# A change to a kernel

A Trainium2 kernel in raw Bass for eight cores. Each change is traced through the code before it is run; then its result is given, and at the end why.

## The inputs

From the reference program:

~~~python
D_MODEL = 1024
BATCH = 16
SEQ = 256
DEPTH = 1
DEC_BATCH = 8
DEC_SEQ = 1024
PAST_LEN = 512
GRID_W = 64
N_DIFF_HEADS = 6
DIFF_HEAD_DIM = 64
DIFF_V_DIM = 2 * DIFF_HEAD_DIM
N_FOURIER_HEADS = 4
FOURIER_HEAD_DIM = 64
D_FOURIER = N_FOURIER_HEADS * FOURIER_HEAD_DIM
D_ATTN = N_DIFF_HEADS * DIFF_V_DIM
D_MIX = D_FOURIER + D_ATTN
D_QK = N_DIFF_HEADS * 2 * DIFF_HEAD_DIM
D_IN = D_FOURIER + 2 * D_QK + D_ATTN
D_FF = 2816
CONV_W = 3
ROPE_THETA = 10000.0
EPS = 1e-6
Q_BLOCK = 128
def setup_inputs(seed: int = 0) -> dict:
    key = jax.random.key(seed)
    ks = jax.random.split(key, 26)
    f32 = jnp.float32
    def nrm(k, shape, s):
        return jax.random.normal(k, shape, f32) * s
    return {
        'x_prompt': nrm(ks[0], (BATCH, SEQ, D_MODEL), 1.0),
        'x_sample': nrm(ks[1], (DEC_BATCH, DEC_SEQ, D_MODEL), 1.0),
        'cache_k': nrm(ks[2], (DEC_BATCH, DEPTH, N_DIFF_HEADS, PAST_LEN, 2, DIFF_HEAD_DIM), 1.0),
        'cache_v': nrm(ks[3], (DEC_BATCH, DEPTH, N_DIFF_HEADS, PAST_LEN, DIFF_V_DIM), 1.0),
        'c': nrm(ks[4], (DEC_BATCH, D_MODEL), 1.0),
        'c_ctx': nrm(ks[5], (D_MODEL,), 1.0),
        'norm1_g': 1.0 + nrm(ks[6], (DEPTH, D_MODEL), 0.02),
        'norm2_g': 1.0 + nrm(ks[7], (DEPTH, D_MODEL), 0.02),
        'w_ada': nrm(ks[8], (DEPTH, D_MODEL, 6 * D_MODEL), 0.5 * D_MODEL ** -0.5),
        'b_ada': nrm(ks[9], (DEPTH, 6 * D_MODEL), 0.02),
        'w_in': nrm(ks[10], (DEPTH, D_MODEL, D_IN), D_MODEL ** -0.5),
        'q_norm_g': 1.0 + nrm(ks[11], (DEPTH, DIFF_HEAD_DIM), 0.02),
        'k_norm_g': 1.0 + nrm(ks[12], (DEPTH, DIFF_HEAD_DIM), 0.02),
        'lam_q1': nrm(ks[13], (DEPTH, DIFF_HEAD_DIM), 0.1),
        'lam_k1': nrm(ks[14], (DEPTH, DIFF_HEAD_DIM), 0.1),
        'lam_q2': nrm(ks[15], (DEPTH, DIFF_HEAD_DIM), 0.1),
        'lam_k2': nrm(ks[16], (DEPTH, DIFF_HEAD_DIM), 0.1),
        'subln_g': 1.0 + nrm(ks[17], (DEPTH, DIFF_V_DIM), 0.02),
        'w_out': nrm(ks[18], (DEPTH, D_MIX, D_MODEL), D_MIX ** -0.5),
        'w_gate': nrm(ks[19], (DEPTH, D_MODEL, D_FF), D_MODEL ** -0.5),
        'w_up': nrm(ks[20], (DEPTH, D_MODEL, D_FF), D_MODEL ** -0.5),
        'conv_w': nrm(ks[21], (DEPTH, CONV_W, D_FF), CONV_W ** -0.5),
        'conv_b': nrm(ks[22], (DEPTH, D_FF), 0.02),
        'w_down': nrm(ks[23], (DEPTH, D_FF, D_MODEL), D_FF ** -0.5),
    }
~~~

## The kernel

This version passes the check below. Parts that the changes do not touch are left out, as marked.

~~~python
import numpy as np
import ml_dtypes
import concourse.bass as bass
import concourse.mybir as mybir
from concourse.bass_utils import run_bass_kernel_spmd
from contextlib import ExitStack
F32 = mybir.dt.float32
BF16 = mybir.dt.bfloat16
AF = mybir.ActivationFunctionType
ALU = mybir.AluOpType
D = 1024
H = 6
DFF = 2816
NFC = DFF // 128
# ... lines 15 to 17 left out
NTOK = 1536
NV = 171
V_BADA, V_N1, V_N2, V_CS, V_CC, V_CW, V_CB, V_QG, V_KG, V_SG = 0, 48, 56, 64, 72, 80, 146, 168, 169, 170
def build_nc():
    nc = bass.Bass("TRN2", target_bir_lowering=False)
    def din(name, shape, dt=F32):
        return nc.dram_tensor(name, list(shape), dt, kind="ExternalInput").ap()
    def dout(name, shape, dt=F32):
        return nc.dram_tensor(name, list(shape), dt, kind="ExternalOutput").ap()
# ... lines 27 to 31 left out
    w_ada = din("w_ada", [24, 128, 8, 256])
# ... lines 33 to 46 left out
    with es:
# ... lines 48 to 51 left out
        ps_all = es.enter_context(nc.psum_tensor("ps_all", [128, 4096], F32))
        def bank(i, n=512, off=0):
            return ps_all[:, i * 512 + off: i * 512 + off + n]
        vec = sb("vec", [128, NV])
        cbf = sb("cbf", [128, 4, 128], BF16)
        blk64, ones_bf, ident, perm = cbf[:, 0, :], cbf[:, 1, :], cbf[:, 2, :], cbf[:, 3, :]
        mods = sb("mods", [128, 6, 8, 2])
        G1 = sb("G1", [128, 8, 2])
        G2 = sb("G2", [128, 8, 2])
        sT = sb("sT", [128, 8, 2], BF16)
        lam_t = sb("lam_t", [128, 8])
        lamb = sb("lamb", [128, 256])
        epsc = sb("epsc", [128, 1])
        tmp16 = sb("tmp16", [128, 3, 16])
        dftc = sb("dftc", [128, 256], BF16)[:]
# ... lines 67 to 73 stand in the diff
            for s_ in shape[1:]:
                n *= s_
            if dt == F32:
                assert off + 4 * n <= ARENA_BYTES
                ap = arena[:, off // 4: off // 4 + n]
            else:
                assert off + 2 * n <= ARENA_BYTES
                ap = arena[:, off // 4: off // 4 + n // 2].bitcast(BF16)
            if len(shape) == 3:
                ap = ap.rearrange("p (a b) -> p a b", a=shape[1])
            elif len(shape) == 4:
                ap = ap.rearrange("p (a b c) -> p a b c", a=shape[1], b=shape[2])
            return ap
        x = [carve(b * 16384, [128, 8, 512]) for b in range(3)]
        hT = carve(49152, [128, 8, NTOK], BF16)
        mixT = hT
        wa0 = [carve(R0 + q * 4096, [128, 8, 256], BF16) for q in range(8)]
# ... lines 91 to 97 stand in the diff
        xfT = carve(R0 + 55584, [128, 2, NTOK], BF16)
        win_slots = [carve(R0 + 61728 + i * 8192, [128, 8, 512], BF16) for i in range(3)]
        sq_r = [carve(R0 + 86304 + i * 1024, [128, 512], BF16) for i in range(2)]
        qnb_r = [carve(R0 + 88352 + i * 1024, [128, 512], BF16) for i in range(2)]
        ln_r = [carve(R0 + 90400 + i * 2048, [128, 512]) for i in range(2)]
        qn_r = [carve(R0 + 94496 + i * 2048, [128, 512]) for i in range(2)]
        t1_r = [carve(R0 + 98592 + i * 2048, [128, 512]) for i in range(2)]
        ropeT = carve(R0 + 102688, [128, 2, 1024])
        cosT, sinT = ropeT[:, 0, :], ropeT[:, 1, :]
        vst_r = [carve(R0 + 113024 + i * 3072, [128, 768]) for i in range(2)]
        kst_r = [carve(R0 + 119168 + i * 2048, [128, 512]) for i in range(2)]
        kT_cache = carve(R0 + 123264, [128, 6, 512], BF16)
        V_cache = carve(R0 + 61728, [128, 4, 6, 130], BF16)
# ... lines 111 to 115 left out
        OS = [carve(oS + i * 4128, [128, 8, 129]) for i in range(2)]
# ... lines 117 to 128 left out
        rs = [carve(oS + i * 128 + 96, [128, 4]) for i in range(2)]
        tsc = [carve(oS + i * 128 + 112, [128, 4]) for i in range(2)]
# ... lines 131 to 142 stand in the diff
        wd = [carve(R0 + o_, [128, NFC, 128], BF16) for o_ in wd_off]
        neglam = lam_t[:, 5:6]
        sgs = lam_t[:, 6:7]
        d_vec, d_cbf, d_lamb = [sem("d_" + n) for n in ("vec", "cbf", "lamb")]
        d_x = [sem("d_x%d" % i) for i in range(3)]
        d_wa0 = [sem("d_wa0_%d" % i) for i in range(8)]
        d_wa1 = [sem("d_wa1_%d" % i) for i in range(4)]
        d_win = [sem("d_win%d" % i) for i in range(3)]
        d_rope, d_dftc, d_dftp, d_dfts, d_vc, d_wout, d_ck = [
            sem("d_" + n) for n in ("rope", "dftc", "dftp", "dfts", "vc", "wout", "ck")]
# ... lines 153 to 160 left out
        ada_mm = sem("ada_mm")
        ada_ev = sem("ada_ev")
        s_G = sem("s_G")
# ... lines 164 to 190 left out
        f2_mm = sem("f2_mm")
# ... lines 192 to 195 left out
        av_mm = sem("av_mm")
# ... lines 197 to 211 left out
        f_ok = sem("f_ok")
        op_mm = sem("op_mm")
        x1_ok = sem("x1_ok")
        sq2_ok = sem("sq2_ok")
        ss2_mm = sem("ss2_mm")
        ln2_ok = sem("ln2_ok")
        rs2_ok = sem("rs2_ok")
        xn2_ok = sem("xn2_ok")
        h2_d = sem("h2_d")
        h2_a = sem("h2_a")
        g_mm = sem("g_mm")
        u_mm = sem("u_mm")
        t1_a = sem("t1_a")
# ... lines 225 to 229 left out
        order = [(m, b) for b in range(3) for m in range(4)] + [(m, b) for m in range(4, 14) for b in range(3)]
        order = [mb for mb in order if mb[0] < 2] + [mb for mb in order if mb[0] >= 2]
# ... lines 232 to 239 stand in the diff
        def rope_no(u):
            return sum(1 for x_ in range(6, u) if order[x_][1] < 2)
# ... lines 242 to 248 left out
        groups = []
        for hh in range(H):
            groups.append(("s", hh, 0))
            groups.append(("p", hh, 1024))
        for hh in range(H):
            groups.append(("s", hh, 512))
        NG = len(groups)
        aun = []
        for gi, (kind, hh, q0) in enumerate(groups):
# ... lines 258 to 260 left out
        NA = len(aun)
        pairs = [(0, 1), (2, 3)]
        av_at = []
        end_step = [0] * NG
        u_next = 0
        while u_next < NA:
            t = len(av_at)
            here = []
            while u_next < NA and u_next <= t - 2 and len(here) < (2 if t - u_next > 2 else 1):
                gi, ti, first, last = aun[u_next]
                if first and gi > 0 and t < end_step[gi - 1] + 2:
                    break
                if last:
                    end_step[gi] = t
                here.append(u_next)
                u_next += 1
# ... lines 277 to 288 stand in the diff
                return kT_own[:, hh, 1024 + 256 * p_ + ti * 128: 1024 + 256 * p_ + (ti + 1) * 128]
            if ti >= 8:
                return kT_cache[:, hh, (ti - 8) * 128:(ti - 7) * 128]
            return kT_own[:, hh, ti * 128:(ti + 1) * 128]
        def v_tile(g, ti, qb):
            kind, hh, q0 = groups[g]
            if kind == "p":
# ... lines 296 to 308 left out
        def pe_program(h):
            def ada_part(j, slots, landed, done, bk):
                for qq in range(4):
                    h.wait_ge(landed[qq], done)
                    for c2 in range(2):
                        c = 2 * qq + c2
                        for k in range(8):
                            ins = h.matmul(bank(bk, 2, 2 * c), slots[qq][:, k, c2 * 128:(c2 + 1) * 128], sT[:, k, :], start=(k == 0), stop=(k == 7))
                    ins.then_inc(ada_mm, 1)
            def sumsq1(b):
                h.wait_ge(sq1_ok, 2 * b + 2)
                for k in range(8):
                    ins = h.matmul(bank(b), ones_bf, sq1[:, k, :], start=(k == 0), stop=(k == 7))
                ins.then_inc(ss1_mm, 1)
# ... lines 323 to 329 left out
            for t in range(NU + 4):
# ... lines 331 to 348 left out
                step = units[t]
                if step[0] == "q":
                    m, b, u = step[1:]
# ... lines 352 to 360 left out
                        h.wait_ge(qn_ok, u - 8)
                    for k in range(8):
# ... lines 363 to 378 stand in the diff
                    h.wait_ge(v_eva, i - 1)
                    h.wait_ge(v_evd, i - 1)
                for k in range(8):
                    h.matmul(bank(B6, 256), hT[:, k, i * 128:(i + 1) * 128], win_slots[0][:, k, 256:512], start=(k == 0), stop=(k == 7))
                for k in range(8):
                    ins = h.matmul(bank(B7), hT[:, k, i * 128:(i + 1) * 128], win_slots[1][:, k, :], start=(k == 0), stop=(k == 7))
                ins.then_inc(v_mm, 1)
# ... lines 386 to 388 left out
            for i in range(12):
# ... lines 390 to 396 left out
                for fc in range(2):
                    ins = h.matmul(bank(i % 4, 256, fc * 256), xfT[:, fc, i * 128:(i + 1) * 128], dftc, start=True, stop=True)
                ins.then_inc(fu_mm, 1)
# ... lines 400 to 402 left out
            for n, (fc, tiles, table, ns, tok0, c0, ncol) in enumerate(f2):
# ... lines 404 to 410 left out
                for jl, j in enumerate(tiles):
                    for cs in range(2):
                        ins = h.matmul(bank(n % 4, ncol), u_tok[:, j, fc * 256 + cs * 128: fc * 256 + cs * 128 + 128],
# ... lines 414 to 423 stand in the diff
            def scores(t):
                g, ti, first, last = aun[t]
                kind, hh, q0 = groups[g]
# ... lines 427 to 429 left out
                halves = [(0, 0, 512)] if kind == "s" else [(0, 0, 256), (1, 256, 256)]
                for p_, c0, n in halves:
                    kt = k_tile(g, ti, p_)
                    q = qT[:, hh, q0 + c0:q0 + c0 + n]
                    h.matmul(bank(pr[0], n, c0), kt[0:64, :], q[0:64, :], start=True, stop=True)
                    ins = h.matmul(bank(pr[1], n, c0), kt[64:128, :], q[64:128, :], start=True, stop=True)
                ins.then_inc(qk_mm, 1)
            def weighted_values(u):
                g, ti, first, last = aun[u]
                E = E_r[u % NE]
                h.wait_ge(e_ok, u + 1)
                for r in range(8):
# ... lines 442 to 444 left out
                    ins = h.matmul(o_region(r), E[:, r // 4, qb * 128:(qb + 1) * 128], v_tile(g, ti, qb),
                                   start=first and r % 3 == 0, stop=last, skip_group_check=True)
                    if last and r in (2, 5):
                        ins.then_inc(o_mm, 1)
                ins.then_inc(av_mm, 1)
# ... lines 450 to 452 left out
            h.wait_ge(f2_eva, 4)
            h.wait_ge(f2_evd, 4)
# ... lines 455 to 496 stand in the diff
                        h.wait_ge(uT_ok, 3 * (f - 2) + b + 2)
                for k in range(8):
# ... lines 499 to 518 stand in the diff
                for b in range(3):
                    up_block(f, b)
            for j in range(24):
# ... lines 522 to 527 left out
                for f in range(NFC):
# ... lines 529 to 532 left out
                    ins = h.matmul(bank(down_bank(j)), wd[d_][:, f, :], uT[:, f, b * 512:(b + 1) * 512], start=(f == 0), stop=(f == NFC - 1))
                ins.then_inc(dn_mm, 1)
        def down_bank(j):
            return (6 * NFC + j) % 8
        def act_program(h):
            cond = vec[:, V_CS:V_CS + 16]
            h.wait_ge(d_vec, 16)
            h.activation(out=tmp16[:, 0, :], in_=cond, func=AF.Exp, scale=-1.0).then_inc(s_cexp, 1)
            h.wait_ge(s_eps, 1)
            def rstd_of(b):
                h.wait_ge(ss1_mm, b + 1)
                h.activation(out=rstd1[b], in_=bank(b), func=AF.Ln, scale=1.0 / D, bias=epsc[:]).then_inc(ln1_ok, 1)
                h.wait_ge(ln1_ok, b + 1)
                h.activation(out=rstd1[b], in_=rstd1[b], func=AF.Exp, scale=-0.5).then_inc(rs1_ok, 1)
            def h_odd(b):
                cnd = 0 if b < 2 else 1
                h.wait_ge(xn_ok, b + 1)
                if b == 0:
                    h.wait_ge(s_G, 1)
                    h.wait_ge(ada_ev, 2)
                for k in range(5, 8):
                    h.activation(out=hT[:, k, b * 512:(b + 1) * 512], in_=xn[b][:, k, :], func=AF.Identity,
                                 scale=G1[:, k, cnd:cnd + 1], bias=mods[:, 0, k, cnd:cnd + 1]).then_inc(h_a, 1)
# ... lines 556 to 566 left out
            for t in range(NU + 4):
                c_ = q_unit(t - 2)
                if c_ and c_[0] >= 2:
# ... lines 570 to 577 left out
                    h.activation(out=ln_r[r], in_=ln_r[r], func=AF.Exp, scale=-0.5).then_inc(rs_ok, 1)
                s_ = q_unit(t - 1)
                if s_:
# ... lines 581 to 584 left out
                    else:
# ... lines 586 to 588 left out
                        h.activation(out=sq_r[u % 2], in_=bank(u % 3), func=AF.Square).then_inc(sq_ok, 1)
# ... lines 590 to 613 left out
                h.activation(out=u_tok[:, i, :], in_=bank(i % 4), func=AF.Copy).then_inc(fu_eva, 1)
            for n, (fc, tiles, table, ns, tok0, c0, ncol) in enumerate(f2):
# ... lines 616 to 621 stand in the diff
                h.wait_ge(qk_mm, t + 1)
                if t >= NE:
                    h.wait_ge(av_mm, t - NE + 1)
                h.activation(out=E.rearrange("p c n -> p (c n)"), in_=ps_all[:, pr[0] * 512: pr[0] * 512 + 1024],
                             func=AF.Exp, scale=0.125).then_inc(e_ok, 1)
                for g in range(NG):
                    if ln_at[g] == t:
                        h.wait_ge(f_vv, g + 1)
# ... lines 630 to 659 stand in the diff
                w1 = vec[:, V_CW + 22 + f:V_CW + 22 + f + 1]
# ... lines 661 to 667 stand in the diff
                h.wait_ge(g_mm, 3 * f + 3)
                h.activation(out=t1[:, 1024:1536], in_=bank(ffn_bank(f, 2)), func=AF.Identity, scale=w1, bias=cb).then_inc(t1_a, 1)
                h.wait_ge(cv_ok, 4 * f + 4)
                h.activation(out=t1, in_=t1, func=AF.Silu).then_inc(si_ok, 1)
        def dve_program(h):
            cond = vec[:, V_CS:V_CS + 16]
            h.memset(epsc[:], EPS).then_inc(s_eps, 1)
            h.wait_ge(s_cexp, 1)
            h.tensor_scalar(out=tmp16[:, 1, :], in0=tmp16[:, 0, :], scalar1=1.0, scalar2=None, op0=ALU.add).then_inc(s_pre, 1)
# ... lines 677 to 679 left out
            h.tensor_tensor(out=sT[:].rearrange("p k c -> p c k"), in0=cond.rearrange("p (c k) -> p c k", c=2),
                            in1=tmp16[:, 2, :].rearrange("p (c k) -> p c k", c=2), op=ALU.mult).then_inc(s_pre, 1)
# ... lines 682 to 684 left out
            h.tensor_tensor(out=lamjunk[:].rearrange("p (a b) -> p a b", a=2), in0=lv[:, :, 0, :], in1=lv[:, :, 1, :], op=ALU.mult).then_inc(s_pre, 1)
            h.wait_ge(s_pre, 4)
            h.tensor_reduce(out=lam_t[:, 0:2], in_=lamjunk[:].rearrange("p (a b) -> p a b", a=2), axis=mybir.AxisListType.X, op=ALU.add).then_inc(s_pre, 1)
            h.wait_ge(s_cexp, 2)
            h.tensor_tensor(out=lam_t[:, 4:5], in0=lam_t[:, 2:3], in1=lam_t[:, 3:4], op=ALU.subtract).then_inc(s_pre, 1)
            h.wait_ge(s_pre, 6)
            h.tensor_scalar(out=lam_t[:, 5:6], in0=lam_t[:, 4:5], scalar1=LAM_INIT, scalar2=-1.0, op0=ALU.add, op1=ALU.mult).then_inc(s_pre, 1)
# ... lines 692 to 698 stand in the diff
                h.wait_ge(ada_ev, evicted)
                h.scalar_tensor_tensor(out=Gm[:], in0=mods[:, j, :, :], scalar=1.0, in1=vec[:, vcol:vcol + 8].unsqueeze(2).to_broadcast([128, 8, 2]),
                                       op0=ALU.add, op1=ALU.mult).then_inc(s_G, 1)
            def xn_of(b):
                h.wait_ge(rs1_ok, b + 1)
                h.tensor_tensor(out=xn[b], in0=x[b], in1=rstd1[b].unsqueeze(1).to_broadcast([128, 8, 512]), op=ALU.mult).then_inc(xn_ok, 1)
            def h_even(b):
                cnd = 0 if b < 2 else 1
                h.wait_ge(xn_ok, b + 1)
                for k in range(5):
                    h.tensor_scalar(out=hT[:, k, b * 512:(b + 1) * 512], in0=xn[b][:, k, :], scalar1=G1[:, k, cnd:cnd + 1],
                                    scalar2=mods[:, 0, k, cnd:cnd + 1], op0=ALU.mult, op1=ALU.add).then_inc(h_d, 1)
# ... lines 711 to 714 left out
            h.wait_ge(s_G, 1)
            h.wait_ge(ada_ev, 2)
# ... lines 717 to 722 left out
            for t in range(NU + 4):
                d = q_unit(t - 4)
                if d and d[0] >= 2 and d[1] < 2:
# ... lines 726 to 732 left out
                    h.tensor_tensor(out=qn_r[r], in0=bank(5), in1=sinT[:, b * 512:(b + 1) * 512], op=ALU.mult).then_inc(t2_ok, 1)
                    h.wait_ge(t2_ok, w + 1)
                    h.tensor_tensor(out=dst[:, hh, b * 512:(b + 1) * 512], in0=t1_r[r], in1=qn_r[r], op=ALU.add).then_inc(qk_ok, 1)
                c_ = q_unit(t - 2)
                if c_ and c_[0] >= 2:
                    m, b, u = c_
                    r = u % 2
                    gcol = vec[:, V_QG:V_QG + 1] if m < 8 else vec[:, V_KG:V_KG + 1]
                    h.wait_ge(rs_ok, u - 5)
                    if b == 2 and m < 8:
                        h.scalar_tensor_tensor(out=qT[:, m - 2, 1024:1536], in0=bank(u % 3), scalar=gcol, in1=ln_r[r], op0=ALU.mult, op1=ALU.mult).then_inc(qn_ok, 1)
                    elif b == 2:
# ... lines 745 to 747 left out
                        h.scalar_tensor_tensor(out=kst_r[m % 2], in0=bank(u % 3), scalar=gcol, in1=ln_r[r], op0=ALU.mult, op1=ALU.mult).then_inc(qn_ok, 1)
                    else:
                        w = rope_no(u)
                        if rope_before(u) > 0:
                            h.wait_ge(qk_ok, rope_before(u))
# ... lines 753 to 761 stand in the diff
                h.wait_ge(v_mm, i + 1)
                if i < 8:
                    h.tensor_copy(out=V_own[:, i, 2:6, 0:128], in_=bank(B7).rearrange("p (h d) -> p h d", d=128)).then_inc(v_evd, 1)
                else:
# ... lines 766 to 769 left out
                    h.wait_ge(v_evd, i + 1)
# ... lines 771 to 777 stand in the diff
            for n, (fc, tiles, table, ns, tok0, c0, ncol) in enumerate(f2):
# ... lines 779 to 785 stand in the diff
                of = o.rearrange("p r d -> p (r d)")
                h.wait_ge(o_mm, 2 * g + 1)
                h.tensor_copy(out=of[:, 0:387], in_=bank(4, 387)).then_inc(o_ev, 1)
                h.wait_ge(o_mm, 2 * g + 2)
                h.tensor_copy(out=of[:, 387:774], in_=bank(5, 387)).then_inc(o_ev, 1)
                h.wait_ge(av_mm, u_last + 1)
# ... lines 792 to 797 stand in the diff
                h.tensor_tensor(out=rsq[s_], in0=rz[s_][:, 0:4], in1=rz[s_][:, 0:4], op=ALU.mult).then_inc(f_rsq, 1)
                h.wait_ge(f_rho, g + 1)
# ... lines 800 to 805 stand in the diff
                h.tensor_reduce(out=ssq[s_], in_=wsq, axis=mybir.AxisListType.X, op=ALU.add).then_inc(f_ss, 1)
                h.wait_ge(f_ss, g + 1)
                h.wait_ge(f_rsq, g + 1)
                h.tensor_tensor(out=vv[s_], in0=ssq[s_], in1=rsq[s_], op=ALU.mult).then_inc(f_vv, 1)
            def scaled(g):
                s_ = g % 2
                h.wait_ge(f_rs, g + 1)
                h.tensor_tensor(out=tsc[s_], in0=rs[s_], in1=rz[s_][:, 0:4], op=ALU.mult).then_inc(f_t, 1)
                h.wait_ge(f_t, g + 1)
                h.tensor_tensor(out=on_r[s_], in0=w_r[s_], in1=tsc[s_].unsqueeze(2).to_broadcast([128, 4, 128]), op=ALU.mult).then_inc(f_on, 1)
            def to_mix(g):
# ... lines 817 to 852 stand in the diff
                w0 = vec[:, V_CW + f:V_CW + f + 1]
                w2 = vec[:, V_CW + 44 + f:V_CW + 44 + f + 1]
# ... lines 855 to 859 left out
                h.scalar_tensor_tensor(out=t1[:, 1:1024], in0=gs[:, 0:1023], scalar=w0, in1=t1[:, 1:1024], op0=ALU.mult, op1=ALU.add).then_inc(cv_ok, 1)
                h.scalar_tensor_tensor(out=taps(t1, 1, 256), in0=gp[:, :, 0:255], scalar=w0, in1=taps(t1, 1, 256), op0=ALU.mult, op1=ALU.add).then_inc(cv_ok, 1)
                h.wait_ge(cv_ok, 4 * f + 1)
                h.scalar_tensor_tensor(out=t1[:, 0:1023], in0=gs[:, 1:1024], scalar=w2, in1=t1[:, 0:1023], op0=ALU.mult, op1=ALU.add).then_inc(cv_ok, 1)
                h.wait_ge(cv_ok, 4 * f + 2)
# ... lines 865 to 871 stand in the diff
                cnd = 0 if b < 2 else 1
                h.wait_ge(dn_mm, j + 1)
# ... lines 874 to 886 stand in the diff
                h.dma_start(out=win_slots[g % 3], in_=w_in[g]).then_inc(d_win[g % 3], 16)
            for qq in range(4):
                h.dma_start(out=wa0[qq], in_=w_ada[4 + qq]).then_inc(d_wa0[qq], 16)
            for qq in range(4):
                h.dma_start(out=wa0[4 + qq], in_=w_ada[qq]).then_inc(d_wa0[4 + qq], 16)
# ... lines 892 to 915 stand in the diff
                h.dma_start(out=wg_r[f % NGU], in_=w_gate[f]).then_inc(d_gu[f % NGU], 16)
                h.dma_start(out=wu_r[f % NGU], in_=w_up[f]).then_inc(d_gu[f % NGU], 16)
            h.wait_ge(f_ok, NG)
            for f in range(NGU):
                load_gu(f)
            h.wait_ge(op_mm, 24)
# ... lines 922 to 925 left out
            for d_, f in ((2, 17), (3, 19), (4, 20), (5, 21)):
                h.wait_ge(u_mm, 3 * f + 3)
# ... lines 928 to 931 left out
        def sp_program(h):
            h.dma_start(out=vec[:], in_=vecT).then_inc(d_vec, 16)
# ... lines 934 to 973 left out
def _consts():
    bf = ml_dtypes.bfloat16
    blk = np.zeros((128, 128), np.float32)
# ... lines 977 to 1064 left out
~~~

## The check

Each version is built for the chip and then run in the instruction-level simulator with its race detector on. The run must end, and the outputs must be finite and agree with the reference within bounds. A version can fail by a data race, a semaphore race, a deadlock, NaN or inf, wrong values, a read of memory that it has not written, or a refusal by the build. The simulator fills memory that was never written with NaN and refuses most reads of bytes that still belong to an earlier tile.

## Change 1, to the kernel above

~~~diff
--- before.py
+++ after.py
@@ -67,7 +67,7 @@
         dftp = sb("dftp", [128, 2, 512], BF16)[:]
         lamjunk = sb("lamjunk", [128, 128])
         R0 = 73728
-        ARENA_BYTES = R0 + 129408
+        ARENA_BYTES = R0 + 131456
         arena = sb("arena", [128, ARENA_BYTES // 4])
         def carve(off, shape, dt=F32):
             n = 1
@@ -91,7 +91,6 @@
         sq1 = carve(R0 + 53248, [128, 8, 512], BF16)
         xn = [carve(R0 + o_, [128, 8, 512]) for o_ in (36864, 86304, 102688)]
         rstd1 = [carve(R0 + 119072 + b * 2048, [128, 512]) for b in range(3)]
-        wa1 = [carve(R0 + q * 4096, [128, 8, 256], BF16) for q in range(4)]
         V_own = carve(R0, [128, 12, 6, 130], BF16)
         qT = carve(R0 + 18720, [128, 6, NTOK], BF16)
         kT_own = carve(R0 + 37152, [128, 6, NTOK], BF16)
@@ -131,12 +130,16 @@
         oS += 256
         assert oS <= R0 + 104736
         wout = carve(R0 + 104736, [128, 8, D], BF16)
+        wa1 = [carve(R0 + o_, [128, 8, 256], BF16) for o_ in (113024, 117120, 104736, 108832)]
+        sq2e = [carve(R0 + o_, [128, 512], BF16) for o_ in [12480 + k * 1024 for k in range(6)] + [55584, 56608]]
+        rstd2e = [carve(R0 + 57632 + i * 2048, [128, 512]) for i in range(2)]
+        xn2e = [carve(R0 + o_, [128, 512]) for o_ in (121120, 129408)]
         uT = carve(R0, [128, NFC, NTOK], BF16)
         NGU = 6
         wg_r = [carve(R0 + 67584 + i * 4096, [128, 8, 128], BF16) for i in range(NGU)]
         wu_r = [carve(R0 + 67584 + i * 4096 + 2048, [128, 8, 128], BF16) for i in range(NGU)]
         sq2 = [carve(R0 + 92160 + i * 1024, [128, 512], BF16) for i in range(3)]
-        rstd2 = [carve(R0 + 95232 + i * 2048, [128, 512]) for i in range(2)]
+        rstd2 = rstd2e + [carve(R0 + 95232, [128, 512])]
         xn2 = [carve(R0 + 99328 + i * 2048, [128, 512]) for i in range(2)]
         t1f = [carve(R0 + 104448 + i * 6144, [128, NTOK]) for i in range(2)]
         wd_off = [116736, 122368, 67584 + 16896, 67584, 67584 + 5632, 67584 + 11264, 116736, 122368]
@@ -232,8 +235,6 @@
         units = []
         for u, (m, b) in enumerate(order):
             units.append(("q", m, b, u))
-            if (m, b) in ((5, 2), (7, 2), (9, 2), (11, 2)):
-                units.append(("ada", 2 + (m - 5) // 2))
         NU = len(units)
         def q_unit(i):
             return units[i][1:] if 0 <= i < NU and units[i][0] == "q" else None
@@ -277,12 +278,51 @@
             assert u_next >= min(t, NA) - NE + 2
             av_at.append(here)
         NSTEP = len(av_at)
-        LN_AFTER, TR_AFTER = 5, 9
+        LN_AFTER, TR_AFTER = 7, 11
         ln_at = [min(end_step[g] + LN_AFTER, NA - 1) for g in range(NG)]
-        tr_at = [end_step[g] + TR_AFTER for g in range(NG)]
+        tr_step, ada_step, op_step, ss_step = [0] * NG, [0] * 16, [0] * 16, [0] * 2
+        b7_users = []
+        mix_of = {2: [g for g in range(NG) if groups[g][0] == "p"][-1], 0: [g for g in range(NG) if groups[g][2] == 0][-1]}
+        n_tr, n_ada, n_op, t = 0, 0, 0, 0
+        b7_next = 0
+        while n_tr < NG or n_op < 18:
+            if t >= b7_next:
+                blk = 2 if n_op < 9 else 0
+                if n_tr < NG and t >= end_step[n_tr] + TR_AFTER:
+                    tr_step[n_tr] = t
+                    b7_users.append(("tr", n_tr))
+                    n_tr += 1
+                    b7_next = t + 2
+                elif n_ada < 16 and t >= 4 + 5 * n_ada:
+                    ada_step[n_ada] = t
+                    b7_users.append(("ada", n_ada))
+                    n_ada += 1
+                    b7_next = t + 2
+                elif n_op < 18 and n_ada == 16 and n_tr > mix_of[blk] and t >= tr_step[mix_of[blk]] + 2:
+                    if n_op % 9 == 8 and t < op_step[n_op - n_op // 9 - 1] + 5:
+                        t += 1
+                        continue
+                    if n_op % 9 == 8:
+                        ss_step[n_op // 9] = t
+                        b7_users.append(("ss", n_op // 9))
+                    else:
+                        op_step[n_op - n_op // 9] = t
+                        b7_users.append(("op", n_op - n_op // 9))
+                    b7_next = t + (5 if n_op % 9 == 8 else 3)
+                    n_op += 1
+            t += 1
+        b7_before = {b7_users[i]: b7_users[i - 1] for i in range(1, len(b7_users))}
+        ATT_STEPS = max(NSTEP, t + 3)
+        blocks = (2, 0, 1)
         fin_order = sorted([(end_step[g] + 0.5, "ev", g) for g in range(NG)]
+                           + [(end_step[g] + 0.6, "w", g) for g in range(NG)]
+                           + [(end_step[g] + 4.7, "sq", g) for g in range(NG)]
                            + [(end_step[g] + LN_AFTER + 1.5, "on", g) for g in range(NG)]
-                           + [(end_step[g] + TR_AFTER + 0.5, "mix", g) for g in range(NG)])
+                           + [(tr_step[g] + 0.5, "mix", g) for g in range(NG)]
+                           + [(ada_step[n] + 0.5, "ada", n) for n in range(16)]
+                           + [(ada_step[15] + 0.6, "g2", 0)]
+                           + [(op_step[j] + 2.5, "x1", j) for j in range(16)]
+                           + [(ss_step[0] + 5.5 + 1.5 * k, "h2", k) for k in range(8)])
         def k_tile(g, ti, p_):
             kind, hh, q0 = groups[g]
             if kind == "p":
@@ -363,16 +403,10 @@
                         ins = h.matmul(bank(u % 3), win_slots[g % 3][:, k, mc * 128:(mc + 1) * 128], hT[:, k, b * 512:(b + 1) * 512],
                                        start=(k == 0), stop=(k == 7))
                     ins.then_inc(pj_mm, 1)
-                else:
-                    j = step[1]
-                    h.wait_ge(ada_ev, j - 1 if j > 2 else 2)
-                    ada_part(j, wa1, d_wa1, 16 * (j - 1), 6 + j % 2)
             h.wait_ge(d_win[0], 32)
             h.wait_ge(d_win[1], 32)
             for i in range(12):
                 B6, B7 = (6, 7) if i % 2 == 0 else (3, 4)
-                if i == 0:
-                    h.wait_ge(ada_ev, 6)
                 if i == 1:
                     h.wait_ge(ln_ok, 36)
                 if i >= 2:
@@ -414,10 +448,44 @@
                                        table[:, jl, cs * ns + c0: cs * ns + c0 + ncol], start=(idx == 0), stop=(idx == 2 * len(tiles) - 1))
                         idx += 1
                 ins.then_inc(f2_mm, 1)
+            def bank7_free(user):
+                kind, n = b7_before.get(user, ("none", 0))
+                if kind == "tr":
+                    h.wait_ge(f_ok, n + 1)
+                if kind == "ada":
+                    h.wait_ge(ada_ev, 2 + n + 1)
+                if kind == "op":
+                    h.wait_ge(x1_ok, n + 1)
+                if kind == "ss":
+                    h.wait_ge(ln2_ok, n + 1)
+            def ada_quarter(n):
+                bank7_free(("ada", n))
+                h.wait_ge(d_wa1[n % 4], 16 * (n // 4 + 1))
+                for c2 in range(2):
+                    for k in range(8):
+                        ins = h.matmul(bank(7, 2, 2 * c2), wa1[n % 4][:, k, c2 * 128:(c2 + 1) * 128], sT[:, k, :], start=(k == 0), stop=(k == 7))
+                ins.then_inc(ada_mm, 1)
+            def out_proj(j, part):
+                b, m = blocks[j // 8], j % 8
+                if part == 0:
+                    bank7_free(("op", j))
+                    h.wait_ge(f_ok, mix_of[b] + 1)
+                    h.wait_ge(d_wout, 16)
+                for k in ((0, 1, 2), (3, 4, 5), (6, 7))[part]:
+                    ins = h.matmul(bank(7), wout[:, k, m * 128:(m + 1) * 128], mixT[:, k, b * 512:(b + 1) * 512], start=(k == 0), stop=(k == 7))
+                if part == 2:
+                    ins.then_inc(op_mm, 1)
+            def sumsq2_all(i, part):
+                if part == 0:
+                    bank7_free(("ss", i))
+                    h.wait_ge(sq2_ok, 8 * i + 8)
+                for k in ((0, 1, 2), (3, 4, 5), (6, 7))[part]:
+                    ins = h.matmul(bank(7), ones_bf, sq2e[k], start=(k == 0), stop=(k == 7))
+                if part == 2:
+                    ins.then_inc(ss2_mm, 1)
             def transposes(g):
                 h.wait_ge(f_on, g + 1)
-                if g > 0:
-                    h.wait_ge(f_ok, g)
+                bank7_free(("tr", g))
                 for qb in range(4):
                     ins = h.matmul(bank(7, 128, qb * 128), on_r[g % 2][:, qb, :], ident, start=True, stop=True)
                 ins.then_inc(f_tr, 1)
@@ -455,42 +523,42 @@
             h.wait_ge(v_cast, 4)
             h.wait_ge(s_ones, 2)
             h.wait_ge(d_vc, 16)
-            for t in range(max(NSTEP, tr_at[-1] + 1)):
+            for t in range(ATT_STEPS):
                 if t < NA:
                     scores(t)
                 if t < NSTEP:
                     for u in av_at[t]:
                         weighted_values(u)
-                for g in range(NG):
-                    if tr_at[g] == t:
-                        transposes(g)
-            def sumsq2(j):
-                h.wait_ge(sq2_ok, j + 1)
-                if j % 8 == 0 and j >= 16:
-                    h.wait_ge(ln2_ok, j // 8 - 1)
-                h.matmul(bank(4 + (j // 8) % 2), ones_bf, sq2[j % 3], start=(j % 8 == 0), stop=(j % 8 == 7)).then_inc(ss2_mm, 1)
+                if t in tr_step:
+                    transposes(tr_step.index(t))
+                if t in ada_step:
+                    ada_quarter(ada_step.index(t))
+                for part in range(3):
+                    if t - part in op_step:
+                        out_proj(op_step.index(t - part), part)
+                    if t - part in ss_step:
+                        sumsq2_all(ss_step.index(t - part), part)
+            def sumsq2(m):
+                h.wait_ge(sq2_ok, 16 + m + 1)
+                h.matmul(bank(6), ones_bf, sq2[m % 3], start=(m == 0), stop=(m == 7)).then_inc(ss2_mm, 1)
             h.wait_ge(f_ok, NG)
             h.wait_ge(e_ok, NA)
-            h.wait_ge(d_wout, 16)
-            for j in range(24):
-                b, m = j // 8, j % 8
-                if j >= 4:
-                    h.wait_ge(x1_ok, j - 3)
+            h.wait_ge(ln2_ok, 2)
+            for m in range(8):
+                if m >= 3:
+                    h.wait_ge(x1_ok, 16 + m - 2)
                 for k in range(8):
-                    ins = h.matmul(bank(j % 4), wout[:, k, m * 128:(m + 1) * 128], mixT[:, k, b * 512:(b + 1) * 512],
+                    ins = h.matmul(bank((1, 4, 7)[m % 3]), wout[:, k, m * 128:(m + 1) * 128], mixT[:, k, 512:1024],
                                    start=(k == 0), stop=(k == 7))
                 ins.then_inc(op_mm, 1)
-                if j >= 2:
-                    sumsq2(j - 2)
-            sumsq2(22)
-            sumsq2(23)
+                if m >= 2:
+                    sumsq2(m - 2)
             def gate_block(f, b):
                 h.wait_ge(d_gu[f % NGU], 32 * (f // NGU + 1))
                 if f == 0:
-                    h.wait_ge(h2_d, 4 * b + 4)
-                    h.wait_ge(h2_a, 4 * b + 4)
-                    h.wait_ge(x1_ok, 24)
-                    h.wait_ge(ln2_ok, 3 if b == 2 else 1)
+                    h.wait_ge(h2_d, (12, 16, 8)[b])
+                    if b < 2:
+                        h.wait_ge(h2_a, 4 * b + 4)
                 else:
                     h.wait_ge(cv_ok, 4 * f)
                     if b < 2 and f >= 2:
@@ -499,20 +567,20 @@
                     ins = h.matmul(bank(ffn_bank(f, b)), wg_r[f % NGU][:, k, :], hT[:, k, b * 512:(b + 1) * 512], start=(k == 0), stop=(k == 7))
                 ins.then_inc(g_mm, 1)
             def up_block(f, b):
-                if f == 0:
-                    h.wait_ge(ln2_ok, 2 if b < 2 else 3)
-                elif b == 2:
+                if f > 0 and b == 2:
                     h.wait_ge(uT_ok, 3 * (f - 1) + 1)
                 for k in range(8):
                     ins = h.matmul(bank(ffn_bank(f, 3 + b)), wu_r[f % NGU][:, k, :], hT[:, k, b * 512:(b + 1) * 512], start=(k == 0), stop=(k == 7))
                 ins.then_inc(u_mm, 1)
+            gate_block(0, 2)
+            sumsq2(6)
+            up_block(0, 2)
+            sumsq2(7)
             gate_block(0, 0)
+            up_block(0, 0)
+            h.wait_ge(x1_ok, 24)
             gate_block(0, 1)
-            h.wait_ge(ln2_ok, 3)
-            up_block(0, 0)
             up_block(0, 1)
-            gate_block(0, 2)
-            up_block(0, 2)
             for f in range(1, NFC):
                 for b in range(3):
                     gate_block(f, b)
@@ -616,6 +684,11 @@
                 if n % 2 == 1:
                     h.wait_ge(f2_mm, n + 1)
                     h.activation(out=mixT[:, fc, tok0 + c0: tok0 + c0 + ncol], in_=bank(n % 4, ncol), func=AF.Copy).then_inc(f2_eva, 1)
+            def rstd_of_block(i):
+                h.wait_ge(ss2_mm, (1, 2, 10)[i])
+                h.activation(out=rstd2[i], in_=bank((7, 7, 6)[i]), func=AF.Ln, scale=1.0 / D, bias=epsc[:]).then_inc(ln2_ok, 1)
+                h.wait_ge(ln2_ok, i + 1)
+                h.activation(out=rstd2[i], in_=rstd2[i], func=AF.Exp, scale=-0.5).then_inc(rs2_ok, 1)
             for t in range(NA):
                 E = E_r[t % NE]
                 pr = pairs[t % 2]
@@ -630,30 +703,22 @@
                         h.activation(out=rs[g % 2], in_=vv[g % 2], func=AF.Ln, scale=1.0 / 128, bias=epsc[:]).then_inc(f_ln, 1)
                         h.wait_ge(f_ln, g + 1)
                         h.activation(out=rs[g % 2], in_=rs[g % 2], func=AF.Exp, scale=-0.5).then_inc(f_rs, 1)
-            def norm2(b):
-                cnd = 0 if b < 2 else 1
-                h.wait_ge(ss2_mm, 8 * b + 8)
-                if b == 2:
-                    h.wait_ge(xn2_ok, 8)
-                h.activation(out=rstd2[b % 2], in_=bank(4 + b % 2), func=AF.Ln, scale=1.0 / D, bias=epsc[:]).then_inc(ln2_ok, 1)
-                h.wait_ge(ln2_ok, b + 1)
-                h.activation(out=rstd2[b % 2], in_=rstd2[b % 2], func=AF.Exp, scale=-0.5).then_inc(rs2_ok, 1)
-            def h2_odd(b, k):
-                cnd = 0 if b < 2 else 1
-                h.wait_ge(xn2_ok, 8 * b + k + 1)
+                if t == ss_step[0] + 2:
+                    rstd_of_block(0)
+            def h2_odd(i, k):
+                b = blocks[i]
+                h.wait_ge(xn2_ok, 8 * i + k + 1)
                 h.activation(out=hT[:, k, b * 512:(b + 1) * 512], in_=xn2[k % 2], func=AF.Identity,
-                             scale=G2[:, k, cnd:cnd + 1], bias=mods[:, 3, k, cnd:cnd + 1]).then_inc(h2_a, 1)
-            for j in range(24):
-                b, m = j // 8, j % 8
-                h.wait_ge(x1_ok, j + 1)
-                if j >= 3:
-                    h.wait_ge(ss2_mm, j - 2)
-                h.activation(out=sq2[j % 3], in_=x[b][:, m, :], func=AF.Square).then_inc(sq2_ok, 1)
-                if b > 0 and m == 2:
-                    norm2(b - 1)
-                if b > 0 and m >= 4:
-                    h2_odd(b - 1, 2 * (m - 4) + 1)
-            norm2(2)
+                             scale=G2[:, k, 0:1], bias=mods[:, 3, k, 0:1]).then_inc(h2_a, 1)
+            rstd_of_block(1)
+            for m in range(8):
+                h.wait_ge(x1_ok, 16 + m + 1)
+                if m >= 3:
+                    h.wait_ge(ss2_mm, 2 + m - 2)
+                h.activation(out=sq2[m % 3], in_=x[1][:, m, :], func=AF.Square).then_inc(sq2_ok, 1)
+                if m % 2 == 1:
+                    h2_odd(1, m)
+            rstd_of_block(2)
             for k in range(1, 8, 2):
                 h2_odd(2, k)
             for f in range(NFC):
@@ -661,7 +726,7 @@
                 cb = vec[:, V_CB + f:V_CB + f + 1]
                 t1 = t1f[f % 2]
                 g0 = ffn_bank(f, 0)
-                h.wait_ge(g_mm, 3 * f + 2)
+                h.wait_ge(g_mm, 3 * f + 2 if f else 3)
                 if f >= 2:
                     h.wait_ge(uT_ok, 3 * (f - 1))
                 h.activation(out=t1[:, 0:1024], in_=ps_all[:, g0 * 512:g0 * 512 + 1024], func=AF.Identity, scale=w1, bias=cb).then_inc(t1_a, 1)
@@ -692,7 +757,7 @@
             h.tensor_scalar(out=lam_t[:, 6:7], in0=vec[:, V_SG:V_SG + 1], scalar1=1.0 - LAM_INIT, scalar2=None, op0=ALU.mult).then_inc(s_pre, 1)
             def ada_mods(g, j):
                 h.wait_ge(ada_mm, 4 * g + 4)
-                bk = (6, 7)[g] if g < 2 else 6 + j % 2
+                bk = 6 + g
                 h.tensor_tensor(out=mods[:, j, :, :], in0=bank(bk, 16).rearrange("p (c t) -> p c t", t=2),
                                 in1=vec[:, V_BADA + j * 8:V_BADA + j * 8 + 8].unsqueeze(2).to_broadcast([128, 8, 2]), op=ALU.add).then_inc(ada_ev, 1)
             def scale_of(Gm, j, vcol, evicted):
@@ -753,9 +818,6 @@
                         h.scalar_tensor_tensor(out=qn_r[r], in0=bank(u % 3), scalar=gcol, in1=ln_r[r], op0=ALU.mult, op1=ALU.mult).then_inc(qn_ok, 1)
                         h.wait_ge(qn_ok, u - 5)
                         h.tensor_tensor(out=t1_r[r], in0=qn_r[r], in1=cosT[:, b * 512:(b + 1) * 512], op=ALU.mult).then_inc(t1_ok, 1)
-                if t < NU and units[t][0] == "ada":
-                    ada_mods(units[t][1], units[t][1])
-            h.wait_ge(ada_ev, 6)
             h.memset(V_own[:, :, :, 128:129], 1.0).then_inc(s_ones, 1)
             for i in range(12):
                 B7 = 7 if i % 2 == 0 else 4
@@ -771,7 +833,6 @@
                     h.wait_ge(v_eva, i + 1)
                     h.tensor_copy(out=V_own[:, i, :, 0:128], in_=vst.rearrange("p (h d) -> p h d", d=128)).then_inc(v_cast, 1)
             h.memset(V_cache[:, :, :, 128:129], 1.0).then_inc(s_ones, 1)
-            scale_of(G2, 4, V_N2, 6)
             for i in range(1, 12, 2):
                 h.wait_ge(fu_mm, i + 1)
                 h.tensor_copy(out=u_tok[:, i, :], in_=bank(i % 4)).then_inc(fu_evd, 1)
@@ -779,7 +840,7 @@
                 if n % 2 == 0:
                     h.wait_ge(f2_mm, n + 1)
                     h.tensor_copy(out=mixT[:, fc, tok0 + c0: tok0 + c0 + ncol], in_=bank(n % 4, ncol)).then_inc(f2_evd, 1)
-            def evict_and_norm(g):
+            def evict(g):
                 s_ = g % 2
                 u_last = max(u for u in range(NA) if aun[u][0] == g)
                 o = OS[s_]
@@ -792,6 +853,9 @@
                 h.tensor_copy(out=of[:, 774:1032], in_=bank(6, 258)).then_inc(o_ev, 1)
                 h.wait_ge(o_ev, 3 * g + 3)
                 h.reciprocal(out=rz[s_].unsqueeze(2), in_=o[:, :, 128:129]).then_inc(f_rz, 1)
+            def combine(g):
+                s_ = g % 2
+                o = OS[s_]
                 h.wait_ge(f_rz, g + 1)
                 h.scalar_tensor_tensor(out=rho[s_].unsqueeze(2), in0=o[:, 0:4, 128:129], scalar=neglam, in1=rz[s_][:, 4:8].unsqueeze(2),
                                        op0=ALU.mult, op1=ALU.mult).then_inc(f_rho, 1)
@@ -800,6 +864,8 @@
                 for qb in range(4):
                     h.scalar_tensor_tensor(out=w_r[s_][:, qb, :], in0=o[:, 4 + qb, 0:128], scalar=rho[s_][:, qb:qb + 1], in1=o[:, qb, 0:128],
                                            op0=ALU.mult, op1=ALU.add).then_inc(f_w, 1)
+            def sum_of_squares(g):
+                s_ = g % 2
                 h.wait_ge(f_w, 4 * g + 4)
                 h.tensor_tensor(out=wsq, in0=w_r[s_], in1=w_r[s_], op=ALU.mult).then_inc(f_sq, 1)
                 h.wait_ge(f_sq, g + 1)
@@ -817,36 +883,56 @@
                 kind, hh, q0 = groups[g]
                 h.wait_ge(f_tr, g + 1)
                 h.tensor_scalar(out=mixT[:, 2 + hh, q0:q0 + 512], in0=bank(7), scalar1=sgs, scalar2=None, op0=ALU.mult).then_inc(f_ok, 1)
+            def ada_quarter_mods(n):
+                j, c0 = 2 + n // 4, 2 * (n % 4)
+                h.wait_ge(ada_mm, 8 + n + 1)
+                h.tensor_tensor(out=mods[:, j, c0:c0 + 2, :], in0=bank(7, 4).rearrange("p (c t) -> p c t", t=2),
+                                in1=vec[:, V_BADA + j * 8 + c0:V_BADA + j * 8 + c0 + 2].unsqueeze(2).to_broadcast([128, 2, 2]), op=ALU.add).then_inc(ada_ev, 1)
+            def residual(j, src_):
+                b, m = blocks[j // 8], j % 8
+                cnd = 0 if b < 2 else 1
+                h.wait_ge(op_mm, j + 1)
+                if j == 0:
+                    h.wait_ge(s_G, 2)
+                h.scalar_tensor_tensor(out=x[b][:, m, :], in0=src_, scalar=mods[:, 2, m, cnd:cnd + 1], in1=x[b][:, m, :],
+                                       op0=ALU.mult, op1=ALU.add).then_inc(x1_ok, 1)
+            def norm2_chunk(i, k):
+                b = blocks[i]
+                cnd = 0 if b < 2 else 1
+                n = 8 * i + k
+                ring = xn2e if i == 0 else xn2
+                h.wait_ge(rs2_ok, i + 1)
+                if i > 0 and k % 2 == 1 and n >= 10:
+                    h.wait_ge(h2_a, (n - 8) // 2)
+                if (i == 0 and k >= 2) or (i > 0 and k % 2 == 0 and n >= 10):
+                    h.wait_ge(h2_d, k - 1 if i == 0 else 8 + (n - 8) // 2)
+                h.tensor_tensor(out=ring[k % 2], in0=x[b][:, k, :], in1=rstd2[i], op=ALU.mult).then_inc(xn2_ok, 1)
+                if i == 0 or k % 2 == 0:
+                    h.wait_ge(xn2_ok, n + 1)
+                    h.tensor_scalar(out=hT[:, k, b * 512:(b + 1) * 512], in0=ring[k % 2], scalar1=G2[:, k, cnd:cnd + 1],
+                                    scalar2=mods[:, 3, k, cnd:cnd + 1], op0=ALU.mult, op1=ALU.add).then_inc(h2_d, 1)
             for key, what, g in fin_order:
                 if what == "ev":
-                    evict_and_norm(g)
+                    evict(g)
+                elif what == "w":
+                    combine(g)
+                elif what == "sq":
+                    sum_of_squares(g)
                 elif what == "on":
                     scaled(g)
+                elif what == "mix":
+                    to_mix(g)
+                elif what == "ada":
+                    ada_quarter_mods(g)
+                elif what == "g2":
+                    scale_of(G2, 4, V_N2, 18)
+                elif what == "x1":
+                    residual(g, bank(7))
                 else:
-                    to_mix(g)
-            def norm2_chunk(b, k):
-                cnd = 0 if b < 2 else 1
-                n = 8 * b + k
-                h.wait_ge(rs2_ok, b + 1)
-                if n >= 2 and k % 2 == 1:
-                    h.wait_ge(h2_a, n // 2)
-                if n >= 2 and k % 2 == 0:
-                    h.wait_ge(h2_d, n // 2)
-                h.tensor_tensor(out=xn2[k % 2], in0=x[b][:, k, :], in1=rstd2[b % 2], op=ALU.mult).then_inc(xn2_ok, 1)
-                if k % 2 == 0:
-                    h.wait_ge(xn2_ok, n + 1)
-                    h.tensor_scalar(out=hT[:, k, b * 512:(b + 1) * 512], in0=xn2[0], scalar1=G2[:, k, cnd:cnd + 1],
-                                    scalar2=mods[:, 3, k, cnd:cnd + 1], op0=ALU.mult, op1=ALU.add).then_inc(h2_d, 1)
-            h.wait_ge(s_G, 2)
-            for j in range(24):
-                b, m = j // 8, j % 8
-                cnd = 0 if b < 2 else 1
-                h.wait_ge(op_mm, j + 1)
-                h.scalar_tensor_tensor(out=x[b][:, m, :], in0=bank(j % 4), scalar=mods[:, 2, m, cnd:cnd + 1], in1=x[b][:, m, :],
-                                       op0=ALU.mult, op1=ALU.add).then_inc(x1_ok, 1)
-                if b > 0 and m >= 4:
-                    norm2_chunk(b - 1, 2 * (m - 4))
-                    norm2_chunk(b - 1, 2 * (m - 4) + 1)
+                    norm2_chunk(0, g)
+            for m in range(8):
+                residual(16 + m, bank((1, 4, 7)[m % 3]))
+                norm2_chunk(1, m)
             for k in range(8):
                 norm2_chunk(2, k)
             for f in range(NFC):
@@ -865,7 +951,7 @@
                 h.scalar_tensor_tensor(out=taps(t1, 0, 255), in0=gp[:, :, 1:256], scalar=w2, in1=taps(t1, 0, 255), op0=ALU.mult, op1=ALU.add).then_inc(cv_ok, 1)
                 h.wait_ge(si_ok, f + 1)
                 for b in range(3):
-                    h.wait_ge(u_mm, 3 * f + b + 1)
+                    h.wait_ge(u_mm, 3 * f + b + 1 if f else 3)
                     h.tensor_tensor(out=uT[:, f, b * 512:(b + 1) * 512], in0=t1[:, b * 512:(b + 1) * 512], in1=bank(ffn_bank(f, 3 + b)), op=ALU.mult).then_inc(uT_ok, 1)
             for j in range(24):
                 d_, b = j // 3, j % 3
@@ -874,13 +960,10 @@
                 h.scalar_tensor_tensor(out=x[b][:, d_, :], in0=bank(down_bank(j)), scalar=mods[:, 5, d_, cnd:cnd + 1], in1=x[b][:, d_, :],
                                        op0=ALU.mult, op1=ALU.add).then_inc(y_ok, 1)
         def pool_program(h):
-            def load_wa1(j):
-                for qq in range(4):
-                    if j == 2:
-                        h.wait_ge(ada_mm, qq + 1)
-                    else:
-                        h.wait_ge(ada_mm, 4 * j - 4 + qq + 1)
-                    h.dma_start(out=wa1[qq], in_=w_ada[4 * j + qq]).then_inc(d_wa1[qq], 16)
+            def load_wa1(n):
+                if n >= 4:
+                    h.wait_ge(ada_mm, 8 + n - 3)
+                h.dma_start(out=wa1[n % 4], in_=w_ada[8 + n]).then_inc(d_wa1[n % 4], 16)
             def load_win(g):
                 if g >= 3:
                     h.wait_ge(pj_mm, last_unit(g - 3) + 1)
@@ -892,24 +975,33 @@
             load_win(0)
             load_win(1)
             load_win(2)
-            load_wa1(2)
             load_win(3)
-            load_wa1(3)
             load_win(4)
-            load_wa1(4)
-            load_wa1(5)
             h.wait_ge(h_d, 15)
             h.dma_start(out=kT_cache, in_=ck).then_inc(d_ck, 16)
             h.wait_ge(v_mm, 12)
             h.dma_start(out=V_cache[:, :, :, 0:128], in_=cv.rearrange("p a (h d) -> p a h d", d=128)).then_inc(d_vc, 16)
-            h.wait_ge(f2_mm, 8)
             h.wait_ge(d_nv[0], 32)
             h.wait_ge(d_nv[1], 32)
             h.wait_ge(v_cast, 4)
             h.wait_ge(d_nk[0], 48)
             h.wait_ge(d_nk[1], 48)
             h.wait_ge(kc_ok, 6)
+            load_wa1(0)
+            load_wa1(1)
+            h.wait_ge(f2_mm, 8)
+            for n in range(2, 16):
+                load_wa1(n)
+            h.wait_ge(ada_mm, 24)
             h.dma_start(out=wout, in_=w_out).then_inc(d_wout, 16)
+            u_p = max(u for u in range(NA) if groups[aun[u][0]][0] == "p")
+            h.wait_ge(av_mm, u_p + 1)
+            for j in range(16):
+                h.wait_ge(x1_ok, j + 1)
+                if j == 8:
+                    h.wait_ge(ss2_mm, 1)
+                xb = x[blocks[j // 8]][:, j % 8, :]
+                h.tensor_tensor(out=sq2e[j % 8], in0=xb, in1=xb, op=ALU.mult).then_inc(sq2_ok, 1)
             def load_gu(f):
                 if f >= NGU:
                     h.wait_ge(u_mm, 3 * (f - NGU) + 3)
~~~

### Trace

1. Hunks in order.
- Arena grows to R0+131456. `wa1` leaves R0 for offsets 113024, 117120, 104736, 108832. New: `sq2e`, `rstd2e`, `xn2e`; `rstd2` becomes three buffers.
- "ada" units leave the projection loop. A bank 7 timetable is added (`tr_step`, `ada_step`, `op_step`, `ss_step`), and `fin_order` carries more kinds.
- PE: `bank7_free`, `ada_quarter`, `out_proj`, `sumsq2_all`; a shorter tail (banks 1, 4, 7, 6); f=0 gate/up order becomes 2, 0, 1.
- ACT: `rstd_of_block`, block 0's normalisation, squares of block 1 only.
- DVE: split finishing functions, `ada_quarter_mods`, `residual`, `norm2_chunk` by block order.
- Pool: quarter loads, then squares into `sq2e` counted on `sq2_ok`.

2. Space. The arena is 73728+131456 = 205184 bytes. The printed tensors add 684+1024+384+64+64+32+32+1024+4+192+512+2048+512 = 6576, giving 211760. The Trainium skill gives about 208 KiB usable, about 212,800 bytes, so about 1,000 remain before padding. Lines 48 to 51 are left out, so a further small allocation there is not excluded. The last carve, 129408+2048 = 131456, exactly meets the assert.

3. Timetable by hand. An s group has 12 units and a p group 2, so NA = 156. End steps are 13, 16, 28, 30, 42, 44, 56, 58, 70, 72, 84, 86, 98, 110, 122, 134, 146, 158, and NSTEP = 159.
Ada quarters fall at 4, 9, 14, 19, 26, 30, 34, 43, 45, 49, 57, 59, 64, 71, 74, 79. Transposes fall at 24, 28, 39, 41, 53, 55, 67, 69, 81, 83, 95, 97, 111, 122, 134, 145, 159, 171. Block 2's projections are at 99, 102, 105, 108, 113, 116, 119, 124, with sums at 129. Block 0's are at 136, 139, 142, 147, 150, 153, 156, 161, with sums at 166. The loop ends at t = 172, so ATT_STEPS = 175 covers every third part.

4. Does ACT ever reach `if t == ss_step[0] + 2`? That is 131, below 156, so the rstd of block 0 is issued. Block 1 of the order (i=1) is issued after the loop.

5. Can the queues deadlock? At t=155 ACT waits `f_vv` 18, having already issued exp 155. DVE's "sq" for g=17 has key 162.7. Items ahead of it include x1 14 (158.5) and mix 16 (159.5). PE can reach 158 and 159 because e_ok is 156. Transpose 16 needs only x1_ok 15 and "on" 16 (154.5), which ACT fed at t=153. Then PE step 166 waits `sq2_ok` 16. Pool gets x1_ok 16 from key 163.5, and its j=8 wait, `ss2_mm` 1, was met at PE step 131. Transpose 171 waits ln2_ok 2, issued by ACT after its loop. No cycle.
Step 134's transpose waits ln2_ok 1: ACT at t=131 needs ss2_mm 1 from PE step 131, which precedes it.

6. Bank 7 ownership. Each user waits for its predecessor's reader: `f_ok`, `ada_ev` 2+n+1, `x1_ok` n+1 or `ln2_ok` n+1. Multi-step users hold three steps while the next starts at least three later. Quarter 0 has no predecessor; the V readers are covered by the printed `h.wait_ge(v_cast, 4)`. Two `start=True` groups in one quarter run one after the other, and clearing bits leaves c2=0's finished data, as the Trainium skill's PSUM page says.

7. Quarter counts. The two initial parts give ada_mm 8 and ada_ev 2. Load n≥4 waits `8 + n - 3`, which is quarter n-4's increment; n=15 waits 20. d_wa1 has one transfer in flight per slot. `w_ada[8 + n]` matches j = 2+n//4. G2 waits ada_ev 18, all sixteen, and residual 0 waits s_G 2, so gate rows and shifts exist first.

8. Overlap of `wa1`. Slots 0 and 1 cover 113024..121216: vst and the first kst buffer. Pool waits d_nv, v_cast, d_nk and kc_ok first. Slots 2 and 3 (104736..112928) cross ropeT and load after f2_mm 8, which is the wait wout used over these bytes. The placement of the Fourier tables is left out. `wout` (to 121120) waits ada_mm 24, all quarter reads.

9. New scratch. V_own tiles take 1560 bytes, so prompt tiles start at 8*1560 = 12480. Six sq2e buffers end at 18624, inside 18720. Pool waits av_mm 84, the last prompt unit, so no reader remains. The other two and `rstd2e` lie in xfT (55584..61728), consumed before f2. `xn2e[0]` starts at wout's end and crosses only the second kst buffer, whose DMA Pool waited for. wd at 116736 crosses it later; op_mm 24 implies x1_ok 21, issued after chunk n=10's `h2_d` 9 wait, so all eight block 2 chunks are done.

10. Does h2 overwrite mixT too early? Columns 1024:1536 are written after rs2_ok 1, which follows ss2_mm 1, sq2_ok 8, x1_ok 8 and so all eight block 2 projections. Block 0 follows the same chain through rs2_ok 2; block 1 needs ss2_mm 10, hence all op_mm.

11. Rings. `on_r`: transpose 12 at 111, "on" 14 at 130.5, and mix 12 stands between on DVE. rs, rz and w_r reuse is two groups away, at least 14 steps, beyond "on" at end+8.5 and behind the `f_tr` wait of that group's mix on DVE, which ACT gets through `f_vv`; wsq is protected by `f_ss`. xn2e: chunk k waits h2_d k-1, releasing chunk k-2. xn2: n=11 waits h2_a 1 and n=17 waits 4; n=10 waits h2_d 9 and n=16 waits 12. Each names the right predecessor.

12. Tail. PE m=3 reuses bank 1 after x1_ok 17. ACT m=7 waits ss2_mm 7, from sumsq2(4) at PE m=6. `sq2_ok` changes producer at 16, but ACT's first square needs x1_ok 17, after PE passed 16, so no mixed count satisfies a wait. h2_d totals 8, 12, 16 and h2_a 4, 8 fit gate order 2, 0, 1.

13. f=0 banks. `ffn_bank` is left out; `down_bank` suggests (6f+i)%8. Then blocks 2 and 0 use banks 2, 5, 0, 3, away from 1, 4, 7, 6, and `h.wait_ge(x1_ok, 24)` precedes banks 1 and 4. ACT and DVE now wait g_mm 3 and u_mm 3, suiting the new order. Gate f=1 in bank 6 waits cv_ok 4, behind ACT's read of bank 6.

14. Removed waits. `ada_ev` 6 protected wa1 under V_own and banks 6 and 7. wa1 has moved; wa0 reads are behind ada_mm 8, on which DVE waited earlier, and PE learns the evictions through h_d. Pool's multiply takes SBUF operands only, legal there.

15. Weighing. No fault appears. The riskiest access is Pool's write of `sq2e` into live V_own, closed by `h.wait_ge(av_mm, u_p + 1)`. Remaining doubt lies in unseen carves and thin space. The forecast is a pass.

Verdict before the run: it passes the check (chance of passing: 83 in 100).

### Result

The version passed the check. It also gave the right result on a Trainium2 chip.

## Why change 1 passed

A near version failed with a data race:

~~~text
PsumBankConflict: PSUM bank conflict (core 0): PE WRITE(ps_all) and the earlier Activation READ(ps_all) both use PSUM bank 1, partitions 0-31, and nothing orders them: the earlier instruction is Activation instruction #404 and engine PE is only synchronized with Activation instructions through #403.
Prior Instruction I-6929 : ACT Activation out=[dt.float32@arena_set+44544:[[51296, 128], [1, 1024]]] in=[dt.float32@ps_all_set:[[4096, 128], [1, 1024]], dt.float32@vec_set+146:[[171, 128], [1, 1]], dt.float32@vec_set+102:[[171, 128], [1, 1]], 0] func=ActivationFunctionType.Identity  update:S[t1_a]++1
[cut]
~~~

From that version to this one:

~~~diff
--- before.py
+++ after.py
@@ -727,5 +727,5 @@
                 t1 = t1f[f % 2]
                 g0 = ffn_bank(f, 0)
-                h.wait_ge(g_mm, 3 * f + 2)
+                h.wait_ge(g_mm, 3 * f + 2 if f else 3)
                 if f >= 2:
                     h.wait_ge(uT_ok, 3 * (f - 1))
@@ -952,5 +952,5 @@
                 h.wait_ge(si_ok, f + 1)
                 for b in range(3):
-                    h.wait_ge(u_mm, 3 * f + b + 1)
+                    h.wait_ge(u_mm, 3 * f + b + 1 if f else 3)
                     h.tensor_tensor(out=uT[:, f, b * 512:(b + 1) * 512], in0=t1[:, b * 512:(b + 1) * 512], in1=bank(ffn_bank(f, 3 + b)), op=ALU.mult).then_inc(uT_ok, 1)
             for j in range(24):
~~~

The easiest place to break was the new f=0 order: `gate_block(0, 2)` runs first, then `gate_block(0, 0)`, then `gate_block(0, 1)`. A count of 2 on `g_mm` now means blocks 2 and 0 are done, not 0 and 1. ACT's first read takes 1024 columns, the banks of blocks 0 and 1, so it needs 3; `h.wait_ge(g_mm, 3 * f + 2 if f else 3)` gives that.

The near version kept 2. Its message shows a read of 1024 columns from the start of `ps_all`, with scale at `vec_set+102`, which is V_CW + 22 + f with f = 0. So it covered banks 0 and 1, and PE's conflicting bank 1 write is likely `gate_block(0, 1)`.

The second changed line does the same for `u_mm`: at f=0 the old b=1 product waited 2, which blocks 2 and 0 already meet, before `up_block(0, 1)`. No message shows that one; not run alone.

The rule comes from the code: `g_mm` and `u_mm` count issue positions, not blocks. The message agrees, and the PSUM page says two engines on one bank and quadrant at once collide. In the kernel before the change the order 0, 1, 2 made those counts right.

The trace in hindsight. The forecast was right. Step 13 decided it: "ACT and DVE now wait g_mm 3 and u_mm 3, suiting the new order", though it did not work out what the old counts would have allowed. One detail of step 9 is false: `xn2e[0]` starts at 121120, so it crosses not only the second kst buffer but also the last 96 bytes of the first kst buffer and of `wa1[1]`, which both end at 121216. It does no harm: Pool waits for both `d_nk` semaphores and for `ada_mm` 24 before it loads `wout`, and the first write of `xn2e` comes after projections that wait for `d_wout`. The recount agrees: 156 units, the end steps, the bank 7 timetable up to 171, ATT_STEPS 175, and 211760 bytes before left-out lines. Step 13's banks were guessed from `down_bank`; the message confirms banks 0 and 1 for gate blocks 0 and 1. Step 2's left-out allocations and step 8's unseen tables were open; the pass settles that the build fits and no race was reported. Step 14's "PE learns the evictions through h_d" rested on left-out lines.

To carry over. When a change reorders the blocks a producer issues on one counting semaphore, recompute for each consumer which blocks its count now stands for, especially where one read spans two PSUM banks.
